# A change to a kernel

A Trainium2 kernel in raw Bass. Each change is traced through the code before it is run; then its result is given, and at the end why.

## The inputs

From the reference program:

~~~python
D_MODEL = 1024
BATCH = 1
SEQ = 256
DEPTH = 2
N_EVEN = (DEPTH + 1) // 2
N_ODD = DEPTH // 2
EPS = 1e-6
GLA_HEADS = 4
GLA_DK = 64
GLA_DV = 128
GLA_RANK = 16
GLA_TAU = 16.0
GLA_CHUNK = 64
GLA_QK = GLA_HEADS * GLA_DK
GLA_V = GLA_HEADS * GLA_DV
SWA_HEADS = 8
SWA_KV_HEADS = 2
SWA_HEAD_DIM = 64
SWA_GROUP = SWA_HEADS // SWA_KV_HEADS
WINDOW = 128
SWA_BLOCK = 128
SWA_Q = SWA_HEADS * SWA_HEAD_DIM
SWA_KV = SWA_KV_HEADS * SWA_HEAD_DIM
N_BUCKETS = 32
MAX_DISTANCE = 128
IN_SPLITS = (GLA_QK, GLA_QK, GLA_V, GLA_V, GLA_RANK, SWA_Q, SWA_KV, SWA_KV)
IN_COLS = GLA_QK + GLA_QK + GLA_V + GLA_V + GLA_RANK + SWA_Q + SWA_KV + SWA_KV
MIX_OUT = GLA_V + SWA_Q
POOL_WINDOWS = (2, 4, 8, 16)
POOL_GROUP = D_MODEL // 4
D_FF = 4 * D_MODEL
DEPTH_2 = 1
PLE_DIM = 256
MOBA_HEADS = 8
MOBA_HEAD_DIM = D_MODEL // 16
MOBA_WIDTH = MOBA_HEADS * MOBA_HEAD_DIM
MOBA_BLOCK = 256
MOBA_TOPK = 3
MOBA_Q_CHUNK = 64
RET_HEADS = 4
RET_HEAD_DIM = D_MODEL // 8
RET_CHUNK = 256
def setup_inputs(seed=0):
    out = dict(first_inputs(seed))
    for name, value in second_inputs(seed + 1).items():
        if name != "x":
            out[name + "_2"] = value
    return out
def setup_inputs(seed=0):
    import zlib
    import numpy as np
    out = dict(_drawn_inputs(seed))
    spreads = {}
    factors = {'gla_b_gate': 6.075,
     'gla_norm_w': 5.666,
     'attn_sinks': 8.0,
     'attn_norm_2': 3.161,
     'ret_norm_2': 7.448,
     'ffn_norm_2': 11.904,
     'conv_b_2': 31.371,
     'ple_norm_2': 200.0,
     'final_norm_2': 23.822,
     'p_2': 8.0,
     'w_ple_2': 8.0,
     'w_ple_gate_2': 8.0}
    for name, (base, spread) in spreads.items():
        noise = np.random.default_rng([zlib.crc32(name.encode()), seed]).standard_normal(out[name].shape)
        drawn = base * np.exp(spread * noise) if base else spread * noise
        out[name] = __import__('jax').numpy.asarray(drawn.astype(out[name].dtype))
    for name, factor in factors.items():
        out[name] = (out[name] * factor).astype(out[name].dtype)
    return out
~~~

## The kernel

This version passes the check below. Parts that the changes do not touch are left out, as marked.

~~~python
from contextlib import ExitStack
import concourse.bass as bass
from concourse import mybir
P = 128
F32 = mybir.dt.float32
F32R = mybir.dt.float32r
I32 = mybir.dt.int32
ALU = mybir.AluOpType
ACT = mybir.ActivationFunctionType
AX_X = mybir.AxisListType.X
S = 256
D = 1024
DT = D // P
COLS = 256
KT = 8
RAW = 4
FF = 4096
FF2 = 2816
F2T = FF2 // P
# ... lines 20 to 26 stand in the diff
ADA_SLOT = [1 if f >= ADA_E else f % 3 for f in range(96)]
ADA_LOADS = [sum(ADA_SLOT[e] == ADA_SLOT[f] and e not in ADA_EARLY for e in range(f + 1)) for f in range(96)]
def ada_before(f):
    return max(e for e in range(f) if ADA_SLOT[e] == ADA_SLOT[f] and e not in ADA_EARLY) + 1
HEADS_GLA = 4
HEADS = 8
NEG = -1e30
HANKEL = 384
POOL_PAD = 16
N_ATTN, N_OUT = 0, 9
# ... lines 37 to 43 left out
C_ID, C_ANTI, C_HOT, C_MASK, C_DIST, C_DECAY, C_CNT = 0, 128, 256, 384, 512, 768, 1792
C_ALL = C_CNT + 4 * POOL_PAD
V_NORM, V_ADAB, V_FINAL, V_ATTN2, V_FFN2, V_PLE2, V_FINAL2 = 0, 32, 128, 136, 144, 152, 160
V_RET, V_PSCALE, V_CONVB, V_GLAW, V_BGATE, V_CONVW, V_C = 168, 172, 180, 202, 203, 205, 271
V_ALL = 279
# ... lines 49 to 53 left out
class Chain:
    def __init__(self, eng, sem):
        self.eng, self.sem, self.count, self.looped = eng, sem, 0, 0
    def __call__(self, ins):
        self.count += 1
        ins.then_inc(self.sem, 1)
        self.eng.wait_ge(self.sem, self.looped + self.count)
def build(nc, x, c, norm_w, ada_w, ada_b, attn_w_in, gla_w_gate, gla_b_gate, gla_norm_w, attn_sinks,
          attn_w_out, rel_bias, pool_w, pool_scale, mlp_w1, mlp_w2, final_norm_w, p_2, attn_norm_2,
          w_in_2, ret_norm_2, w_out_2, ffn_norm_2, w_up_2, w_gate_2, conv_w_2, conv_b_2, w_down_2,
          ple_norm_2, w_ple_2, w_ple_gate_2, final_norm_2, shape_consts, out):
    scratch = nc.dram_tensor("bias_rows", [HEADS, HANKEL], F32)
    def k_major(w):
        return w.rearrange("(t p) n -> p t n", p=P)
    w_in = k_major(attn_w_in[0])
# ... lines 69 to 79 left out
    ATTN_COLS = (2064, 1552, 0, 256, 1808, 512, 768, 1024, 1280)
    GLR_COL = 1536
    ctx = ExitStack()
    with ctx:
# ... lines 84 to 99 left out
        HN = [sb(f"HN{s}", [P, 2, S]) for s in range(2)]
# ... lines 101 to 104 left out
        ones = sb("ones", [P, P])
# ... lines 106 to 108 left out
        C = sb("C", [P, C_DECAY + 4 * POOL_PAD])
        V = sb("V", [P, V_ALL])
        c_silu = sb("c_silu", [P, DT])
        c_tmp = sb("c_tmp", [P, DT])
# ... lines 113 to 120 left out
        with ExitStack() as att:
# ... lines 122 to 127 left out
            PR = sb("PR", [P, 2, 2, S], F32, att)
# ... lines 129 to 142 left out
            rb = sb("rb", [32, HEADS], F32, att)
# ... lines 144 to 150 left out
        with ExitStack() as gated:
            f_hi = sb("f_hi", [P, F2T, S], F32R, gated)
            f_lo = sb("f_lo", [P, F2T, S], F32R, gated)
# ... lines 154 to 162 left out
        pool_squares = (sq_sum, sq, *HN)
# ... lines 164 to 166 left out
        def sums_of(m, part):
            return late_acc if m == 3 or (m, part) == (2, GATE) else ada_acc
# ... lines 169 to 173 left out
        x_rows = wide[:, 0:4, :].rearrange("p (k a) b -> p k (a b)", k=2)
        hankel = MIX
        t8 = SS[0:HEADS, :, :, :].rearrange("p a b s -> p (a b s)")[:, 0:HANKEL]
        vrows = PR[:, 0, :, :].rearrange("p a s -> p (a s)").rearrange("p (n s) -> p n s", n=4)
        ident, anti = C[:, C_ID:C_ID + P], C[:, C_ANTI:C_ANTI + P]
        chunk_mask = C[:, C_MASK:C_MASK + P].bitcast(I32)
        C_CNT_AT = C_DECAY
# ... lines 181 to 187 left out
        V4r = GE[:, :, :].rearrange("p t s -> p (t s)").rearrange("p (k f) -> p k f", k=2)
        DECAY = GV[:, :, :].rearrange("p a (b c) -> p (a b) c", c=S)
        G = [ctx.enter_context(nc.psum_tensor(f"G{n}", [P, 512], F32)) for n in range(4)]
        A = [ctx.enter_context(nc.psum_tensor(f"A{n}", [P, 512], F32)) for n in range(4)]
        def halves(bank):
# ... lines 193 to 200 stand in the diff
        early_full = sems(*(f"early_full{n}" for n in range(8)))
        hi_done, lo_done, block_used, ada_used = sems("hi_done", "lo_done", "block_used", "ada_used")
        g_free = sems(*(f"g_free{n}" for n in range(4)))
        a_full = sems(*(f"a_full{n}" for n in range(4)))
        a_free = sems(*(f"a_free{n}" for n in range(4)))
        down_half, down_free0, down_free1 = sems("down_half", "down_free0", "down_free1")
        dve_step, act_step, pe_step = sems("dve_step", "act_step", "pe_step")
        norm_ready, hhi_ready, h_ready, ssq_ready, rstd_ready, ms5_scaled = sems(
            "norm_ready", "hhi_ready", "h_ready", "ssq_ready", "rstd_ready", "ms5_scaled")
        e5_hi, e5_ready = sems("e5_hi", "e5_ready")
        pool_done = sem("pool_done")
        acc_clear, mod_ready, setup_ready, c_sigmoid = sems("acc_clear", "mod_ready", "setup_ready", "c_sigmoid")
        g_split, g_ready, max_ready, prob_ready, prob_scaled, mix_ready = sems(
            "g_split", "g_ready", "max_ready", "prob_ready", "prob_scaled", "mix_ready")
        z_ready, decay_ready, exp_ready, gla_ready, osq_ready, ors_ready = sems(
            "z_ready", "decay_ready", "exp_ready", "gla_ready", "osq_ready", "ors_ready")
        vt_ready, am_clear, st_first, silu_exp = sems("vt_ready", "am_clear", "st_first", "silu_exp")
        uhi_ready, u_ready, pool_normed, pool_shifted, pool_squared = sems(
            "uhi_ready", "u_ready", "pool_normed", "pool_shifted", "pool_squared")
        conv_ready, gelu_ready, fhi_ready, f_ready = sems("conv_ready", "gelu_ready", "fhi_ready", "f_ready")
        e6_hi, e6_ready, x_ready = sems("e6_hi", "e6_ready", "x_ready")
        phi_ready, ple_done, token_ms, token_rstd, rows_dve, rows_act = sems(
            "phi_ready", "ple_done", "token_ms", "token_rstd", "rows_dve", "rows_act")
        fin2_in, gate_half, row_ready, row_squared = sems("fin2_in", "gate_half", "row_ready", "row_squared")
# ... lines 225 to 230 left out
                take(f"scores{r}{v}", v % 2)
            if 1 <= v <= ATT_UNITS:
                take(f"turned{r}{v - 1}", 2)
            if v >= 2:
                take(f"att_out{r}{v - 2}", 3)
# ... lines 236 to 244 stand in the diff
                (1, (S0[1], S0[3], "gs0", S0[5], S0[7], "gm1")),
                (2, ("glr", "gate0a", *T0[0:3], "kend", *T0[3:5], "ds0", T0[5], "go1", *T0[6:8])),
                (3, ("vt", "logits", "gate0b", *V0[0:2], "gs1", *V0[2:4], "ds1", "ds2", *V0[4:8]))):
            for name in names:
                take(name, bank)
        take_each(("scale1a", 3), ("scale1b", 0), ("shift1a", 1), ("shift1b", 3), ("ms1", 2), ("gate1", 3),
# ... lines 251 to 256 left out
        take_each(*((f"rs{h}", h % 2) for h in range(4)))
        take_each(("ro0", 2), ("ro1", 3), ("rm0", 0), ("rm1", 1), ("rv0", 2), ("rv1", 3), ("ms6", 2),
                  ("rows0", 2), ("rows1", 3), ("rows2", 2), ("ms7", 3), ("rows3", 2))
        def bank_empty(pe, name):
            bank, before = USE[name]
            if before:
                pe.wait_ge(a_free[bank], before)
            return A[bank]
        def bank_done(name, ins):
            ins.then_inc(a_full[USE[name][0]], 1)
        def bank_full(eng, name):
            bank, before = USE[name]
            eng.wait_ge(a_full[bank], before + 1)
            return A[bank]
        def bank_read(name, ins):
            ins.then_inc(a_free[USE[name][0]], 1)
        def bank_was_read(eng, name):
            bank, before = USE[name]
            eng.wait_ge(a_free[bank], before + 1)
        PARTS = ("shift", "scale", "gate")
# ... lines 277 to 281 left out
        @block.sync
        def _(sp):
            def load(n, src, i=0):
                if n >= RAW:
                    sp.wait_ge(lo_done, n - RAW + 1 + i * 4)
# ... lines 287 to 292 stand in the diff
                at = 0
                for vec in (final_norm_w, attn_norm_2, ffn_norm_2, ple_norm_2, final_norm_2, ret_norm_2,
                            pool_scale, conv_b_2, gla_norm_w, gla_b_gate):
                    flat = vec if len(vec.shape) == 1 else vec.rearrange("a d -> (a d)")
                    r = flat.rearrange("(t p) -> t p", p=P)
# ... lines 298 to 307 stand in the diff
                             ).then_inc(small_in, 16)
# ... lines 309 to 319 stand in the diff
                    load(N_OUT + j, w_out1[:, :, j * COLS:(j + 1) * COLS])
                for layer in range(2):
                    with sp.Fori(0, 4) as i:
                        for j in range(4):
                            load(N_UP[layer] + j, w_up1[layer][:, :, bass.ds(i * 4 * COLS + j * COLS, COLS)], i)
                    with sp.Fori(0, 4) as i:
                        for j in range(4):
                            load(N_DOWN[layer] + j,
                                 w_down1[layer][:, j * KT:(j + 1) * KT, bass.ds(i * COLS, COLS)], i)
                    if layer == 0:
                        load(N_POOL, w_pool)
                for j in range(14):
                    load(N_IN2 + j, w_in2[:, :, j * COLS:(j + 1) * COLS])
                    if j == 4:
                        sp.wait_ge(h_ready, 4 * SPLIT["n5"] + 1)
                        sp.dma_start(DECAY, shape_consts[:, C_DECAY:C_CNT].rearrange(
                            "p (h s) -> p h s", h=4)).then_inc(decay_in, 16)
                    if j == 5:
                        sp.wait_ge(h_ready, 4 * SPLIT["n5"] + 4)
                        sp.dma_start(p_rows[:, :, :], p_2[0, 0].rearrange("(k p) d -> p k d", p=P)
                                     ).then_inc(p_in, 16)
                sp.wait_ge(lo_done, N_PLE - RAW + 1)
                sp.dma_start(raw[N_PLE % RAW][:, :, :].rearrange("p (k g) n -> p k (g n)", k=2), w_ple
                             ).then_inc(raw_full[N_PLE % RAW], 16)
                for j in range(4):
                    load(N_OUT2 + j, w_out2[:, :, j * COLS:(j + 1) * COLS])
                with sp.Fori(0, 5) as i:
                    for j in range(4):
                        w = w_up2 if j % 2 == 0 else w_gate2
                        load(N_FFN + j, w[:, :, bass.ds(i * 2 * COLS + (j // 2) * COLS, COLS)], i)
                for j in (20, 21):
                    w = w_up2 if j % 2 == 0 else w_gate2
                    load(N_FFN + j, w[:, :, 10 * COLS:11 * COLS])
                sp.wait_ge(e6_ready, 4)
                sp.dma_start(FIN2[:, :], bass.AP(final_norm_2.tensor, final_norm_2.offset, [[0, P], [1, D]])
                             ).then_inc(fin2_in, 16)
                for g in range(4):
                    for j in range(3):
                        load(N_FDOWN + 3 * g + j,
                             w_down2[:, j * KT:j * KT + FDOWN_KT[j], g * COLS:(g + 1) * COLS])
                for j in range(4):
                    load(N_PLEG + j, w_pleg[:, :, j * COLS:(j + 1) * COLS])
                for k, done in ((1, rows_dve), (0, rows_act)):
                    sp.wait_ge(done, 1)
                    sp.dma_start(out[0, k * P:(k + 1) * P, :], orow[:, k, :]).then_inc(out_done, 16)
                sp.wait_ge(out_done, 32)
        @block.gpsimd
        def _(pool):
            def load(f, m, k, part):
                pool.dma_start(ada_raw[ADA_SLOT[f]][:, :], ada[m][:, k, part * D:(part + 1) * D]).then_inc(
# ... lines 370 to 377 stand in the diff
                    continue
                if f >= 9:
                    pool.wait_ge(ada_used, ada_before(f))
                load(f, 0, k, part)
            for f in range(ADA_B, ADA_C):
                pool.wait_ge(ada_used, ada_before(f))
                load(f, 1, (f - ADA_B) // 2, (SCALE, SHIFT)[f % 2])
                if f == 28:
                    bank_was_read(pool, "kend")
                    pool.memset(AM, 0.0).then_inc(am_clear, 1)
            def load_at(f, m, part, i):
                pool.dma_start(ada_raw[ADA_SLOT[f]][:, :],
                               ada[m][:, bass.ds(i, 1), part * D:(part + 1) * D].rearrange(
                                   "p a n -> p (a n)")).then_inc(ada_full[ADA_SLOT[f]], 16)
            THIRDS = (((1, GATE), (2, SCALE), (2, SHIFT)), ((2, GATE), (3, SCALE), (3, SHIFT)))
            for q, (m, part) in enumerate(THIRDS[0]):
                pool.wait_ge(ada_used, ada_before(ADA_C + q))
                load(ADA_C + q, m, 0, part)
            bank_was_read(pool, "shift1b")
            pool.memset(ada_acc[:, :, :], 0.0)
            pool.memset(late_acc[:, :, :], 0.0).then_inc(acc_clear, 1)
            with pool.Fori(1, DT) as i:
                for q, (m, part) in enumerate(THIRDS[0]):
                    pool.wait_ge(ada_used, i * 3 + (ADA_C + q - 2))
                    load_at(ADA_C + q, m, part, i)
            with pool.Fori(0, DT) as i:
                for q, (m, part) in enumerate(THIRDS[1]):
                    pool.wait_ge(ada_used, i * 3 + (ADA_D + q - 2))
                    load_at(ADA_D + q, m, part, i)
            bank_was_read(pool, "gate2")
            pool.memset(late_acc[:, GATE, :], 0.0).then_inc(acc_clear, 1)
            with pool.Fori(0, DT) as i:
                pool.wait_ge(ada_used, i + ADA_E)
                load_at(ADA_E, 3, GATE, i)
        @block.tensor
        def _(pe):
# ... lines 414 to 423 left out
            def feature_tile(n, dst, cols, kts, hi, lo, start=True, stop=True, split=None):
                for a, (kb, ka) in enumerate(kts):
# ... lines 426 to 487 left out
            def mean_square(norm, squares=sq_sum):
                pe.wait_ge(ssq_ready, SQUARES[norm])
                dst = bank_empty(pe, f"ms{norm}")
                for m in range(2):
                    last = pe.matmul(dst[:, 0:S], ones[:, :], squares[:, m, :], start=m == 0, stop=m == 1)
                bank_done(f"ms{norm}", last)
            def turn_sums(m, name, blocks):
                part = PARTS.index(name)
                for half in range(2):
                    dst = bank_empty(pe, f"{name}{m}{'ab'[half]}")
                    pe.wait_ge(ada_used, blocks)
                    for t in range(4):
                        at = (4 * half + t) * P
                        last = pe.transpose(dst[:, t * P:(t + 1) * P], sums_of(m, part)[:, part, at:at + P],
                                            ident)
                    bank_done(f"{name}{m}{'ab'[half]}", last)
            def add_sums(m, name, blocks):
                part = PARTS.index(name)
                dst = bank_empty(pe, f"{name}{m}")
                pe.wait_ge(ada_used, blocks)
                for t in range(DT):
                    last = pe.matmul(dst[:, t:t + 1], sums_of(m, part)[:, part, t * P:(t + 1) * P],
                                     ones[:, 0:1], start=True, stop=True)
                bank_done(f"{name}{m}", last)
            def scale_and_shift(m):
                for name in ("scale", "shift"):
                    turn_sums(m, name, {1: ADA_C, 3: ADA_E}[m])
            def scores(r, v):
                hp, b = v // 2, v % 2
                dst = halves(bank_empty(pe, f"scores{r}{v}"))
# ... lines 518 to 525 left out
                bank_done(f"scores{r}{v}", last)
            def turned(r, w):
                pe.wait_ge(prob_scaled, ATT_UNITS * r + w + 1)
                dst = bank_empty(pe, f"turned{r}{w}")
                for e in range(2):
                    for k in range(w % 2 + 1):
                        at = (2 * e + k) * P
                        last = pe.transpose(dst[:, at:at + P], PR[:, w % 2, e, k * P:k * P + P], ident)
                bank_done(f"turned{r}{w}", last)
            def weighted(r, w):
                hp, b = w // 2, w % 2
                bank_was_read(pe, f"turned{r}{w}")
                dst = bank_empty(pe, f"att_out{r}{w}")
                for e in range(2):
                    col = (2 * hp + e) * 64 if r else hp // 2 * 64
                    for k in range(b + 1):
                        last = pe.matmul(dst[64 * e:64 * e + 64, 0:P], V4[:, k, col:col + 64],
                                         PT[:, w % 2, 2 * e + k, :], start=k == 0, stop=k == b)
                bank_done(f"att_out{r}{w}", last)
            def attention(r, v):
                if v < ATT_UNITS:
                    scores(r, v)
                if 1 <= v <= ATT_UNITS:
# ... lines 549 to 579 stand in the diff
            dst = bank_empty(pe, "glr")
            for t in range(DT):
                last = product(dst[0:16, 0:S], g_hi[:, t, :], g_lo[:, t, :], h_hi[:, t, :], h_lo[:, t, :],
                               t == 0, t == DT - 1)
            bank_done("glr", last)
            pe.wait_ge(vt_ready, 1)
            dst = bank_empty(pe, "vt")
            for k in range(2):
                last = pe.transpose(dst[:, k * P:k * P + P], VT[:, k * P:k * P + P], ident)
            bank_done("vt", last)
            feature_block(1, 1)
            bank_was_read(pe, "glr")
            dst = bank_empty(pe, "logits")
# ... lines 593 to 595 left out
            bank_done("logits", last)
# ... lines 597 to 602 left out
            turn_sums(0, "gate", ADA_B)
# ... lines 604 to 615 left out
            dst = bank_empty(pe, "kend")
            for m in range(2):
                for k in range(2):
                    at = (2 * m + k) * P
                    last = pe.transpose(dst[:, at:at + P], KE[:, m, k * P:k * P + P], ident)
            bank_done("kend", last)
# ... lines 622 to 624 left out
            for k in range(2):
                dst = bank_empty(pe, f"gs{k}")
# ... lines 627 to 641 left out
            def increments(name, steps):
                dst = bank_empty(pe, name)
                for a, (m, ch) in enumerate(steps):
                    rows = slice(64 * (ch % 2), 64 * (ch % 2) + 64)
# ... lines 646 to 715 left out
            for k, squares in enumerate((sq_sum, sq)):
                pe.wait_ge(ssq_ready, SQUARES[1] - 1 + k)
# ... lines 718 to 762 left out
            for j in range(3, 14):
# ... lines 764 to 773 left out
                if j == 12:
                    pe.wait_ge(p_in, 16)
# ... lines 776 to 862 left out
            def gate_block(j):
                n = N_PLEG + j
                block_ready(n)
                for k in range(2):
                    u = U_PLEG + 2 * j + k
                    g_empty(u)
                    last = token_tile(n, G[u % 4][:, 0:COLS], k, slice(0, COLS))
# ... lines 870 to 874 left out
            for ks in (range(6), range(6, 8)):
                for k in range(2):
                    toks = slice(k * P, k * P + P)
                    for t in ks:
                        if k == 0 and t % 2 == 0:
                            pe.wait_ge(h_ready, 4 * SPLIT["n7"] + t // 2 + 1)
                        o, wh, wl = G[(U_PLEG + k) % 4][:, 0:COLS], w_hi[n % 2][:, t, :], w_lo[n % 2][:, t, :]
# ... lines 882 to 886 left out
                if ks[0] == 0:
                    pe.wait_ge(ssq_ready, SQUARES[7])
                    sums = bank_empty(pe, "ms7")
                    for k in range(2):
                        for m in range(2):
                            last = pe.matmul(sums[:, k:k + 1], sq_sum[:, m, k * P:k * P + P], ones[:, 0:1],
                                             start=m == 0, stop=m == 1)
                    bank_done("ms7", last)
# ... lines 895 to 898 left out
        def _(dve):
            chain = Chain(dve, dve_step)
            ada_at = [0]
            def split_lo(n, i=0):
                k = k_tiles(n)
                dve.wait_ge(hi_done, n + 1 + i * 4)
                dve.tensor_tensor(w_lo[n % 2][:, 0:k, :], raw[n % RAW][:, 0:k, :],
                                  w_hi[n % 2][:, 0:k, :].bitcast(F32), ALU.subtract).then_inc(lo_done, 1)
            def ada_sum(f, m, k, part, i=0):
# ... lines 908 to 910 left out
                    dve.wait_ge(early_full[n], 16)
                else:
                    src = ada_raw[ADA_SLOT[f]][:, :]
                    dve.wait_ge(ada_full[ADA_SLOT[f]], 16 * ADA_LOADS[f] + i * 32)
                acc = sums_of(m, part)[:, part, :]
                if m < 2 and k == 0 and part != GATE or f == 2 * DT:
                    dve.tensor_scalar(acc, src, c_silu[:, 0:1], None, ALU.mult).then_inc(ada_used, 1)
                    return
                since = (3 if ADA_C <= f < ADA_E else 1 if f >= ADA_E or 2 * DT <= f < ADA_B else 2)
                step = 2 if f >= ADA_E else 6
                dve.wait_ge(ada_used, f - since + 1 + i * step)
                dve.scalar_tensor_tensor(out=acc, in0=src, scalar=c_silu[:, bass.ds(i * 2 + k, 1)], in1=acc,
                                         op0=ALU.mult, op1=ALU.add).then_inc(ada_used, 1)
            def ada_next(count):
                for f in range(ada_at[0], ada_at[0] + count):
                    if f < ADA_B:
                        part, k = first_block(f)
                        ada_sum(f, 0, k, part)
                    else:
                        ada_sum(f, 1, (f - ADA_B) // 2, (SCALE, SHIFT)[f % 2])
                ada_at[0] += count
            THIRDS = (((1, GATE), (2, SCALE), (2, SHIFT)), ((2, GATE), (3, SCALE), (3, SHIFT)))
            def ada_pair(layer, n, i):
                m, part = THIRDS[layer][n % 3]
                ada_sum((ADA_C, ADA_D)[layer] + n, m, n // 3, part, i)
            def part(m, name):
                at = PARTS.index(name) * DT
                b = V_ADAB + 3 * DT * m + at
                if f"{name}{m}" in USE:
                    src = bank_full(dve, f"{name}{m}")
                    ins = dve.tensor_tensor(MOD[:, m, at:at + DT], src[:, 0:DT], V[:, b:b + DT], ALU.add)
                    bank_read(f"{name}{m}", ins)
                    bank_was_read(dve, f"{name}{m}")
                    return None
                for half in "ab":
                    src = bank_full(dve, f"{name}{m}{half}")
                    t = 4 * "ab".index(half)
                    ins = dve.tensor_reduce(part_sums[:, t:t + 4],
                                            src[:, :].rearrange("p (t k) -> p t k", t=4), AX_X, ALU.add)
                    bank_read(f"{name}{m}{half}", ins)
                    bank_was_read(dve, f"{name}{m}{half}")
                return dve.tensor_tensor(MOD[:, m, at:at + DT], part_sums[:, :], V[:, b:b + DT], ALU.add)
            def factor(m):
                return dve.scalar_tensor_tensor(out=GAIN[:, m, :], in0=MOD[:, m, DT:2 * DT], scalar=1.0,
                                                in1=V[:, DT * m:DT * (m + 1)], op0=ALU.add, op1=ALU.mult)
            def modulation(m):
                chain(part(m, "scale"))
                factor(m)
                part(m, "shift").then_inc(mod_ready, 1)
                dve.wait_ge(mod_ready, m + (m < 2))
            ssq = [0]
            def add_squares(t, first):
                into = sq_sum if first else sq
                ins = dve.tensor_tensor(into[:, :, :], X[:, t:t + 2, :], X[:, t:t + 2, :], ALU.mult)
                if not first:
                    chain(ins)
                    ins = dve.tensor_tensor(sq_sum[:, :, :], sq_sum[:, :, :], sq[:, :, :], ALU.add)
                ins.then_inc(ssq_ready, 1)
                ssq[0] += 1
                dve.wait_ge(ssq_ready, ssq[0])
# ... lines 971 to 990 left out
            def residual_tile(phase, n, g, m, gate, i=0):
# ... lines 992 to 998 left out
                if gate is None:
                    part = HN[0][:, m, :]
                    dve.tensor_tensor(part, A[m][:, 0:S], rstd[:, :], ALU.mult).then_inc(free, 1)
# ... lines 1002 to 1015 left out
                dve.tensor_tensor(sq_sum[:, m, :], sq_sum[:, m, :], sq[:, m, :], ALU.add
                                  ).then_inc(ssq_ready, 1)
# ... lines 1018 to 1029 left out
            def norm(split, k, gain, shift=None, roots=rstd, before_last=None):
                dve.wait_ge(rstd_ready, k + 1)
                for p in range(5):
# ... lines 1033 to 1043 left out
                    if p >= 1:
                        dve.wait_ge(norm_ready, 4 * NORMED[split] + p)
                        low_pair(split, p - 1, HN[(p - 1) % 2][:, :, :], shift=shift)
# ... lines 1047 to 1049 left out
            def biased(r, v):
                hp, b = v // 2, v % 2
                keys = S if b else P
                src = halves(bank_full(dve, f"scores{r}{v}"))
                s = SS[:, v % 2, :, 0:keys]
                bank_read(f"scores{r}{v}",
                          dve.tensor_tensor(s, src[:, :, 0:keys],
                                            BIAS[:, 2 * hp:2 * hp + 2, S - keys:S], ALU.add))
                bank_was_read(dve, f"scores{r}{v}")
# ... lines 1059 to 1074 left out
            def attended(r, v):
                t, b = v // 2 + (0 if r else 4), v % 2
                src = bank_full(dve, f"att_out{r}{v}")
                bank_read(f"att_out{r}{v}", dve.tensor_copy(MIX[:, t, b * P:b * P + P], src[:, 0:P]))
# ... lines 1079 to 1086 left out
            dve.memset(ones[:, :], 1.0)
            dve.memset(eps6[:, :], EPS)
            dve.memset(eps5[:, :], GN_EPS)
            dve.memset(one[:, :], 1.0)
            dve.memset(reset[:, :], 1.0)
            dve.memset(ST[:, :, :, :], 0.0)
# ... lines 1093 to 1118 stand in the diff
            split_lo(2)
            ada_next(5)
            for q in range(4):
                bank_was_read(dve, f"flip{q}")
            dve.wait_ge(small_in, 48)
            biased(0, 0)
            split_lo(3)
            scaled(0, 0)
            biased(0, 1)
            dve.wait_ge(z_ready, 1)
            chain(dve.scalar_tensor_tensor(out=GZ, in0=GZ, scalar=0.0, in1=GA, op0=ALU.min,
                                           op1=ALU.subtract))
            chain(dve.tensor_scalar(GZ, GZ, 1.0 / 16.0, None, ALU.mult))
# ... lines 1132 to 1134 left out
            chain(part(0, "gate"))
# ... lines 1136 to 1138 left out
            ada_next(1)
# ... lines 1140 to 1147 left out
            ada_next(2)
            split_lo(6)
            biased(0, 4)
            ada_next(1)
            scaled(0, 4)
            dve.wait_ge(am_clear, 1)
            for k in range(2):
                src = bank_full(dve, f"gs{k}")
                bank_read(f"gs{k}", dve.copy_predicated(AM[:, k, :, :], spread(chunk_mask, 4),
                                                        src[:, :].rearrange("p (h s) -> p h s", h=4)))
            ada_next(1)
            split_lo(7)
            biased(0, 5)
            ada_next(2)
            scaled(0, 5)
            ada_next(1)
            def increments(name, at, m, ch):
                src = bank_full(dve, name)
# ... lines 1166 to 1173 left out
            def gate_of(n):
# ... lines 1175 to 1179 left out
                dve.tensor_tensor(g, halves(G[n % 4]), e, ALU.mult).then_inc(g_free[n % 4], 1)
# ... lines 1181 to 1284 left out
            for g in range(5):
                if g < 4:
# ... lines 1287 to 1298 left out
                    count = spread(C[:, C_CNT_AT + g * POOL_PAD:C_CNT_AT + (g + 1) * POOL_PAD], 2)
# ... lines 1300 to 1345 left out
            dve.wait_ge(decay_in, 16)
# ... lines 1347 to 1476 left out
        def _(act):
            chain = Chain(act, act_step)
            def split_hi(n, i=0):
                k = k_tiles(n)
                act.wait_ge(raw_full[n % RAW], 16 * (n // RAW + 1) + i * 16)
                if n >= 2:
                    act.wait_ge(block_used, n - 1 + i * 4)
                act.activation(w_hi[n % 2][:, 0:k, :], raw[n % RAW][:, 0:k, :], ACT.Copy
                               ).then_inc(hi_done, 1)
            def root(norm):
                src = bank_full(act, f"ms{norm}")
                bank_read(f"ms{norm}", act.activation(ln_ms[:, :], src[:, 0:S], ACT.Ln, bias=eps6[:, 0:1],
                                                      scale=1.0 / D))
                bank_was_read(act, f"ms{norm}")
                act.activation(rstd[:, :], ln_ms[:, :], ACT.Exp, scale=-0.5).then_inc(rstd_ready, 1)
            def high_norm(split, shift=None, before_last=None):
                for p in range(4):
# ... lines 1494 to 1499 left out
                    else:
                        for m in range(2):
                            t = 2 * p + m
                            ins = act.activation(h_hi[:, t, :], src[:, m, :], ACT.Identity,
                                                 bias=shift[:, t:t + 1])
# ... lines 1505 to 1508 left out
            def leave(n, u, dst, scale=1.0):
                act.wait_ge(block_used, n + 1)
                act.activation(dst, halves(G[u % 4]), ACT.Copy, scale=scale).then_inc(g_free[u % 4], 1)
            def silu_parts(n, u, sigmoid, plain):
                act.wait_ge(block_used, n + 1)
                act.activation(plain, halves(G[u % 4]), ACT.Copy)
                act.activation(sigmoid, halves(G[u % 4]), ACT.Sigmoid).then_inc(g_free[u % 4], 1)
            def prob_turned(r, w):
                src = bank_full(act, f"turned{r}{w}")
                dst = PT[:, w % 2, :, :].rearrange("p (e k) s -> p e k s", e=2)[:, :, 0:w % 2 + 1, :]
                bank_read(f"turned{r}{w}", act.activation(
# ... lines 1520 to 1532 left out
            def attended(v):
                t, b = v // 2 + 4, v % 2
                src = bank_full(act, f"att_out0{v}")
                bank_read(f"att_out0{v}", act.activation(MIX[:, t, b * P:b * P + P], src[:, 0:P], ACT.Copy))
# ... lines 1537 to 1541 left out
            def head_roots(names, eps, roots):
                for m, name in enumerate(names):
                    src = bank_full(act, name)
                    bank_read(name, act.activation(roots[m], halves(src), ACT.Ln, bias=eps[:, 0:1],
                                                   scale=1.0 / P))
# ... lines 1547 to 1565 stand in the diff
            act.wait_ge(block_used, 1)
            act.activation(VT, G[0][:, S:2 * S], ACT.Copy).then_inc(vt_ready, 1)
            act.activation(K4[:, 0, :], G[0][:, 0:S], ACT.Copy)
            act.activation(K4[64:128, 1, :], G[0][0:64, 0:S], ACT.Copy)
            act.activation(K4[0:64, 1, :], G[0][64:128, 0:S], ACT.Copy).then_inc(g_free[0], 1)
            split_hi(2)
            src = bank_full(act, "glr")
            bank_read("glr", act.activation(GL[:, :], src[0:16, 0:S], ACT.Copy))
            src = bank_full(act, "vt")
            bank_read("vt", act.activation(V4[:, :, 0:P], src[:, 0:2 * P].rearrange("p (k f) -> p k f", k=2),
                                           ACT.Copy))
            leave(1, 1, Q4[:, 0:2, :], 0.125)
            split_hi(3)
            probs(0, 0)
            src = bank_full(act, "logits")
            for m in range(2):
                act.activation(GZ[:, m, :], halves(src)[:, m, :], ACT.Identity,
                               bias=V[:, V_BGATE + m:V_BGATE + m + 1])
            for m in range(2):
                ins = act.activation(GA[:, m, :], halves(src)[:, m, :], ACT.Abs,
                                     bias=V[:, V_BGATE + m:V_BGATE + m + 1])
            bank_read("logits", ins)
            bank_was_read(act, "logits")
            chain(act.activation(GA, GA, ACT.Exp, scale=-1.0))
# ... lines 1590 to 1592 left out
            split_hi(4)
# ... lines 1594 to 1596 left out
            act.activation(ENB, GB, ACT.Exp, scale=-1.0)
            for m in range(2):
                for ch in range(4):
                    toks = slice(ch * 64, ch * 64 + 64)
                    ins = act.activation(KE[:, m, toks], GB[:, m, toks], ACT.Exp, scale=-1.0,
# ... lines 1602 to 1607 left out
            split_hi(5)
# ... lines 1609 to 1665 left out
            act.wait_ge(ssq_ready, SQUARES[1] - 1)
            act.activation(sq[:, :, :], X[:, 6:8, :], ACT.Square).then_inc(ssq_ready, 1)
            split_hi(N_OUT + 5)
            root(1)
            act.wait_ge(mod_ready, 2)
            high_norm("n1", MOD[:, 1, 0:DT])
            def mlp(layer):
# ... lines 1673 to 1687 left out
                with act.Fori(0, 4) as i:
                    for j in range(4):
                        if layer and j == 3:
                            for m in range(2):
                                act.wait_ge((down_free0, down_free1)[m], i + 7)
                                at = bass.ds(i * 2 + m, 1)
                                act.activation(e_hi[:, at, :].rearrange("p a s -> p (a s)"),
                                               X[:, at, :].rearrange("p a s -> p (a s)"), ACT.Identity,
                                               scale=gain5[:, at]).then_inc(e5_hi, 1)
# ... lines 1697 to 1716 left out
            act.wait_ge(mod_ready, 3)
# ... lines 1718 to 1723 left out
            act.activation(rstd5[:, :], ln_ms5[:, :], ACT.Exp, scale=-0.5).then_inc(rstd_ready, 1)
# ... lines 1725 to 1731 left out
            for j in range(3, 14):
# ... lines 1733 to 1741 left out
                if j == 12:
                    src = bank_full(act, "pt")
                    act.activation(p_hi, halves(src), ACT.Copy).then_inc(phi_ready, 1)
# ... lines 1745 to 1819 left out
            def gate(j, k):
# ... lines 1821 to 1827 left out
                act.activation(SG[j % 2][:, k, :], G[u % 4][:, 0:COLS], ACT.Sigmoid,
                               scale=t_rstd7[:, k:k + 1]).then_inc(g_free[u % 4], 1)
# ... lines 1830 to 1882 left out
def kernel(**inputs):
# ... lines 1884 to 1889 left out
    for name in [*_INS, "shape_consts"]:
        a = _np.ascontiguousarray(inputs[name]) if name in inputs else shape_constants()
        arrays[f"in_{name}_dram"] = a
        args.append(nc.dram_tensor(f"in_{name}_dram", a.shape, _mybir.dt.from_np(a.dtype), kind="ExternalInput").ap())
    for i, (shape, dtype) in enumerate(_OUTS):
        dt = _mybir.dt.from_np(_np.dtype(dtype))
        args.append(nc.dram_tensor(f"out_{i}_dram", shape, dt, kind="ExternalOutput").ap())
# ... lines 1897 to 1900 left out
~~~

## The check

Each version is built for the chip and then run in the instruction-level simulator with its race detector on. The run must end, and the outputs must be finite and agree with the reference within bounds. A version can fail by a data race, a semaphore race, a deadlock, NaN or inf, wrong values, a read of memory that it has not written, or a refusal by the build. The simulator fills memory that was never written with NaN and refuses most reads of bytes that still belong to an earlier tile.

## Change 1, to the kernel above

~~~diff
--- before.py
+++ after.py
@@ -20,7 +20,7 @@
 EPS = 1e-6
 GN_EPS = 1e-5
 def first_block(t):
-    return ((1, 0)[t % 2], t // 2) if t < 2 * DT else (2, t - 2 * DT)
+    return (1, 0, 2)[t // DT], t % DT
 SHIFT, SCALE, GATE = 0, 1, 2
 ADA_B, ADA_C, ADA_D, ADA_E = 24, 40, 64, 88
 ADA_EARLY = (3, 4, 5, 6, 7, 8, 19, 20)
@@ -193,8 +193,8 @@
             return bank[:, :].rearrange("p (t s) -> p t s", t=2)
         def sems(*names):
             return [sem(n) for n in names]
-        consts_in, vecs_in, x_in, small_in, glr_in, table_out, table_in, decay_in, p_in, out_done = sems(
-            "consts_in", "vecs_in", "x_in", "small_in", "glr_in", "table_out", "table_in", "decay_in",
+        c_in, consts_in, vecs_in, x_in, small_in, glr_in, table_out, table_in, decay_in, p_in, out_done = sems(
+            "c_in", "consts_in", "vecs_in", "x_in", "small_in", "glr_in", "table_out", "table_in", "decay_in",
             "p_in", "out_done")
         raw_full = sems(*(f"raw_full{n}" for n in range(RAW)))
         ada_full = sems(*(f"ada_full{n}" for n in range(3)))
@@ -236,9 +236,9 @@
         def take_each(*names):
             for name, bank in names:
                 take(name, bank)
-        take_each(("vecs", 0), ("table", 1), ("x0", 2), ("x1", 3), ("x2", 0), ("x3", 1), ("flip0", 2),
-                  ("flip1", 3), ("flip2", 0), ("flip3", 1), ("ms0", 2), ("scale0a", 3), ("scale0b", 0), ("shift0a", 1),
-                  ("shift0b", 2))
+        take_each(("c", 1), ("vecs", 0), ("table", 1), ("x0", 2), ("x1", 3), ("x2", 0), ("x3", 1),
+                  ("ms0", 2), ("scale0a", 3), ("scale0b", 0), ("flip0", 1), ("flip1", 2), ("flip2", 3), ("flip3", 0),
+                  ("shift0a", 1), ("shift0b", 2))
         S0, T0, V0 = ([f"{name}0{v}" for v in range(ATT_UNITS)] for name in ("scores", "turned", "att_out"))
         for bank, names in (
                 (0, (S0[0], S0[2], S0[4], S0[6], "go0", "gm0")),
@@ -287,6 +287,8 @@
                 sp.dma_start(raw[n % RAW][:, 0:k_tiles(n), :], src).then_inc(raw_full[n % RAW], 16)
             with nc.allow_non_contiguous_dma(reason="weight blocks"):
                 sp.dma_start(C[:, 0:C_DECAY], shape_consts[:, 0:C_DECAY]).then_inc(consts_in, 16)
+                sp.dma_start(vrows[0:DT, 3, :], c[0].rearrange("(t p) -> t p", p=P)).then_inc(c_in, 16)
+                sp.dma_start(x_rows, x[0].rearrange("(k p) d -> p k d", p=P)).then_inc(x_in, 16)
                 sp.dma_start(C[:, C_DECAY:], shape_consts[:, C_CNT:C_ALL]).then_inc(consts_in, 16)
                 rows = [(norm_w.rearrange("l s (t p) -> (l s t) p", p=P), 32, 0, 0),
                         (ada_b.rearrange("l s (t p) -> (l s t) p", p=P), 96, 0, 32)]
@@ -298,10 +300,8 @@
                     rows.append((r, r.shape[0], 1, at))
                     at += r.shape[0]
                 rows.append((conv_w_2[0].rearrange("j (t p) -> (j t) p", p=P), 3 * F2T, 2, 0))
-                rows.append((c[0].rearrange("(t p) -> t p", p=P), DT, 3, 0))
                 for r, count, slot, at in rows:
                     sp.dma_start(vrows[at:at + count, slot, :], r).then_inc(vecs_in, 16)
-                sp.dma_start(x_rows, x[0].rearrange("(k p) d -> p k d", p=P)).then_inc(x_in, 16)
                 sp.dma_start(rb[:, :], rel_bias).then_inc(small_in, 16)
                 sp.dma_start(w_gla[:, :], gla_w_gate[0]).then_inc(small_in, 16)
                 sp.dma_start(sinks[:, :], bass.AP(attn_sinks.tensor, attn_sinks.offset, [[0, P], [1, HEADS]])
@@ -309,11 +309,13 @@
                 sp.dma_start(g_raw[:, :, :], w_in[:, :, GLR_COL:GLR_COL + 16]).then_inc(glr_in, 16)
                 bank_was_read(sp, "table")
                 sp.dma_start(scratch.ap(), t8[:, :]).then_inc(table_out, 16)
+                load(N_ATTN, w_in[:, :, ATTN_COLS[0]:ATTN_COLS[0] + COLS])
                 sp.wait_ge(table_out, 16)
+                sp.wait_ge(ada_used, 10)
                 sp.dma_start(hankel[:, :, :],
                              bass.AP(scratch, 0, [[1, P], [HANKEL, HEADS], [1, S]])).then_inc(table_in, 16)
-                for j, col in enumerate(ATTN_COLS):
-                    if 1 <= j < RAW:
+                for j, col in enumerate(ATTN_COLS[1:], 1):
+                    if j < RAW:
                         sp.wait_ge(ada_used, (14, 16, 16)[j - 1])
                     load(N_ATTN + j, w_in[:, :, col:col + COLS])
                 for j in range(4):
@@ -370,8 +372,6 @@
                     ada_full[ADA_SLOT[f]], 16)
             for f in range(3 * DT):
                 part, k = first_block(f)
-                if f == 3:
-                    pool.wait_ge(vecs_in, 16 * 14)
                 if f in ADA_EARLY:
                     n = ADA_EARLY.index(f)
                     pool.dma_start(early[n], ada[0][:, k, part * D:(part + 1) * D]).then_inc(early_full[n], 16)
@@ -549,31 +549,43 @@
                     turned(r, v - 1)
                 if v >= 2:
                     weighted(r, v - 2)
-            pe.wait_ge(consts_in, 32)
-            pe.wait_ge(vecs_in, 16 * 14)
+            pe.wait_ge(consts_in, 16)
+            pe.wait_ge(c_in, 16)
+            bank_done("c", pe.transpose(bank_empty(pe, "c")[:, 0:DT], vrows[0:DT, 3, :], C[0:DT, C_ID:C_ID + DT]))
+            def turn_x(q):
+                dst = bank_empty(pe, f"x{q}")
+                for t in range(2):
+                    for k in range(2):
+                        last = pe.transpose(dst[:, t * S + k * P:t * S + k * P + P],
+                                            x_rows[:, k, (2 * q + t) * P:(2 * q + t + 1) * P], ident)
+                bank_done(f"x{q}", last)
+            pe.wait_ge(x_in, 16)
+            turn_x(0)
+            turn_x(1)
+            pe.wait_ge(vecs_in, 16 * 13)
             dst = bank_empty(pe, "vecs")
-            for slot, count, at in ((0, P, 0), (1, 77, 128), (2, 3 * F2T, V_CONVW), (3, DT, V_C)):
+            for slot, count, at in ((0, P, 0), (1, 77, 128), (2, 3 * F2T, V_CONVW)):
                 last = pe.transpose(dst[:, at:at + count], vrows[0:count, slot, :],
                                     C[0:count, C_ID:C_ID + count])
             bank_done("vecs", last)
             pe.wait_ge(small_in, 48)
             bank_done("table", pe.matmul(bank_empty(pe, "table")[0:HEADS, 0:P], rb[:, :],
                                          C[0:32, C_HOT:C_HOT + P], start=True, stop=True))
-            pe.wait_ge(x_in, 16)
+            turn_x(2)
+            turn_x(3)
+            dst = bank_empty(pe, "ms0")
             for q in range(4):
-                dst = bank_empty(pe, f"x{q}")
-                for t in range(2):
-                    for k in range(2):
-                        last = pe.transpose(dst[:, t * S + k * P:t * S + k * P + P],
-                                            x_rows[:, k, (2 * q + t) * P:(2 * q + t + 1) * P], ident)
-                bank_done(f"x{q}", last)
+                pe.wait_ge(ssq_ready, q + 1)
+                for m in range(2):
+                    last = pe.matmul(dst[:, 0:S], ones[:, :], pool_squares[q][:, m, :],
+                                     start=q == 0 and m == 0, stop=q == 3 and m == 1)
+            bank_done("ms0", last)
+            turn_sums(0, "scale", DT)
             pe.wait_ge(table_in, 16)
             for q in range(4):
                 dst = bank_empty(pe, f"flip{q}")
                 bank_done(f"flip{q}", pe.matmul(halves(dst), anti, hankel[:, 2 * q:2 * q + 2, :],
                                                 start=True, stop=True))
-            mean_square(0)
-            turn_sums(0, "scale", 2 * DT - 1)
             turn_sums(0, "shift", 2 * DT)
             feature_block(0, 0, split="n0")
             pe.wait_ge(g_ready, 1)
@@ -1093,26 +1105,30 @@
             dve.memset(t8[:, :], NEG).then_inc(setup_ready, 1)
             dve.wait_ge(setup_ready, 1)
             chain(dve.memset(reset[:, :].rearrange("p (c j) -> p c j", j=64)[:, :, 0:1], 0.0))
+            dve.wait_ge(c_sigmoid, 1)
+            src = bank_full(dve, "c")
+            ins = dve.tensor_tensor(c_silu[:, :], c_tmp[:, :], src[:, 0:DT], ALU.mult)
+            bank_read("c", ins)
+            bank_was_read(dve, "c")
+            ada_next(5)
             src = bank_full(dve, "vecs")
-            bank_read("vecs", dve.tensor_copy(V[:, :], src[:, 0:V_ALL]))
+            bank_read("vecs", dve.tensor_copy(V[:, 0:V_C], src[:, 0:V_C]))
             src = bank_full(dve, "table")
             bank_read("table", dve.tensor_copy(t8[:, P:2 * P], src[0:HEADS, 0:P]))
             bank_was_read(dve, "vecs")
             dve.tensor_tensor(final_sq[:, :], V[:, V_FINAL:V_FINAL + DT], V[:, V_FINAL:V_FINAL + DT], ALU.mult)
             dve.tensor_tensor(gain5[:, :], V[:, V_FINAL:V_FINAL + DT], V[:, V_ATTN2:V_ATTN2 + DT], ALU.mult)
-            dve.wait_ge(c_sigmoid, 1)
-            chain(dve.tensor_tensor(c_silu[:, :], c_tmp[:, :], V[:, V_C:V_C + DT], ALU.mult))
-            for t in range(2 * DT):
-                ada_next(1)
-                if t % 2 and 3 <= t < 11:
-                    q = (t - 3) // 2
-                    bank_was_read(dve, f"x{q}")
-                    add_squares(2 * q, q == 0)
+            ada_next(7)
             dve.wait_ge(g_split, 1)
             dve.tensor_tensor(g_lo[:, :, :], g_raw[:, :, :], g_hi[:, :, :].bitcast(F32), ALU.subtract
                               ).then_inc(g_ready, 1)
+            chain(part(0, "scale"))
+            factor(0)
             split_lo(0)
-            modulation(0)
+            ada_next(4)
+            part(0, "shift").then_inc(mod_ready, 1)
+            dve.wait_ge(mod_ready, 1)
+            ssq[0] = 4
             norm("n0", 0, GAIN[:, 0, :], MOD[:, 0, 0:DT])
             split_lo(1)
             ada_next(3)
@@ -1547,19 +1563,20 @@
                 for m, name in enumerate(names):
                     bank_was_read(act, name)
                     act.activation(roots[m], roots[m], ACT.Exp, scale=-0.5).then_inc(ors_ready, 1)
-            bank_was_read(act, "vecs")
-            act.activation(c_tmp[:, :], V[:, V_C:V_C + DT], ACT.Sigmoid).then_inc(c_sigmoid, 1)
+            src = bank_full(act, "c")
+            act.activation(c_tmp[:, :], src[:, 0:DT], ACT.Sigmoid).then_inc(c_sigmoid, 1)
             act.preload_act_table_set(ROOTS)
             for q in range(4):
                 src = bank_full(act, f"x{q}")
+                act.activation(pool_squares[q][:, :, :], halves(src), ACT.Square).then_inc(ssq_ready, 1)
                 bank_read(f"x{q}", act.activation(X[:, 2 * q:2 * q + 2, :], halves(src), ACT.Copy))
             act.wait_ge(glr_in, 16)
             act.activation(g_hi[:, :, :], g_raw[:, :, :], ACT.Copy).then_inc(g_split, 1)
+            split_hi(0)
+            root(0)
             for q in range(4):
                 src = bank_full(act, f"flip{q}")
                 bank_read(f"flip{q}", act.activation(BIAS[:, 2 * q:2 * q + 2, :], halves(src), ACT.Copy))
-            split_hi(0)
-            root(0)
             act.wait_ge(mod_ready, 1)
             high_norm("n0", MOD[:, 0, 0:DT])
             split_hi(1)
~~~

### Trace

1. The hunks in order.
 - `first_block` now gives scale for f 0–7, shift for 8–15, gate for 16–23. It drives the loads and sums into `ada_acc`.
 - A new semaphore `c_in` is added.
 - Bank order: `c` takes bank 1 first, and the `flip` names move behind `scale0a`/`scale0b`.
 - Sync queue: `c` and `x` rows load early, `vecs_in` drops to 13 loads, `load(N_ATTN)` moves up, and `ada_used` 10 gates the hankel load.
 - Gpsimd: the `vecs_in` wait at f 3 goes.
 - PE: `c` transpose, `turn_x`, `ms0` from four square tiles, scale sums after DT blocks, flips later.
 - DVE: `c_silu` from PSUM, `ada_next` in runs 5, 7, 4, and `modulation(0)` split into parts.
 - ACT: sigmoid from PSUM, squares into `pool_squares`, `split_hi(0)` and `root(0)` ahead of the flips.

2. `first_block`. Old order for t < 16: t=0 (1,0), t=1 (0,0), t=2 (1,1), t=3 (0,1), so scale and shift alternated. New order: t=0 (1,0), t=1 (1,1), ..., t=7 (1,7), t=8 (0,0), t=15 (0,7), t=16 (2,0). All 24 pairs appear once. Gpsimd and `ada_next` both call the function, so tile and accumulator agree.

3. First terms. `if m < 2 and k == 0 and part != GATE or f == 2 * DT` takes the plain multiply at f=0 (scale), f=8 (shift) and f=16 (gate). Each accumulator is therefore written before it is read; no stale data there.

4. Later terms. `in1=acc` and `out=acc`, so a block reads what the previous block of the same part wrote. Who was that previous block? Under the old order it was f-2; now it is f-1 for f 1–7 and 9–15. The wait is `dve.wait_ge(ada_used, f - since + 1 + i * step)`, with `since = (3 if ADA_C <= f < ADA_E else 1 if f >= ADA_E or 2 * DT <= f < ADA_B else 2)`. The diff leaves this line alone.
 - f=1: since is 2, and the wait is `ada_used >= 0`, met at once. It reads `ada_acc[:, SCALE, :]`, written by f=0, whose completion would be `ada_used` 1.
 - f=4: the wait is 3, met when f 0, 1 and 2 have completed. f=3 wrote the same row and would be count 4.
 - f=15: the wait is 14, while f=14 is count 15.
 - f=17: since is 1, the wait is 17, and f=16 is complete. The gate run is right.

5. Can another wait order f-1 before f? Each block also waits for its data.
 - For f=1, `ada_full[1]` counts a load that gpsimd issues with no `ada_used` wait, since only `f >= 9` waits.
 - For early blocks it is `early_full[n]`, a DMA completion unrelated to the sum in the printed lines.
 - For f=12, slot 0, the earlier holder is f=9, so the load waits on `ada_used` 10, below the 12 that f=11 would give.
 - Lines 908–910 are left out, but they sit before the early-block wait and belong to source selection; the accumulator wait is printed.
 Within `ada_next(5)` f 0–4 follow one another with no other instruction from the helper. So no printed wait covers the pair.

6. Does the engine's queue order the two? The Trainium skill's VectorE page states that the DRAIN does not make a same-engine read-after-write safe: a `tensor_copy` reading the tail of the tile just written saw stale columns without a semaphore. The kernel itself agrees: `since` is 1 where gate blocks follow one another, and `Chain` waits after each dependent step. The pair f=0, f=1 is thus an unordered write and read of the same 1024 columns, and the f=1 write over the f=0 write is unordered as well.

7. The rest, for an earlier failure. Bank 1: `c` is read by ACT (`ACT.Sigmoid`, `c_sigmoid`) and then by DVE after `dve.wait_ge(c_sigmoid, 1)`. Only DVE increments `a_free` once, and `table` waits for that. `c_silu` is complete before `ada_next(5)` because of `bank_was_read(dve, "c")`. No conflict.

8. Could the new waits form a cycle? The sync queue waits for `ada_used` 10. DVE reaches 12 after `table`, which needs `small_in` 48 and `vecs_in` 13*16, and those loads stand earlier on the sync queue. The vecs count is 13: 2 named rows, 10 in the loop, 1 `conv_w_2`. That matches. `scale0a` needs `ada_used` 8 and bank 3 free of `x1`. DVE then holds at `part(0, "scale")` having summed 12 blocks. `split_lo(0)` needs `hi_done` 1 from ACT, whose `split_hi(0)` needs raw block 0, issued before the hankel wait. `shift0a` follows `flip0` on bank 1, and ACT reaches the flips after `root(0)`. No cycle appears.

9. `ms0`: ACT writes the four `pool_squares` tiles with `ssq_ready` 1–4, and PE waits `q + 1` before each pair. Start is at the first matmul and stop at the last, in bank 2 after `x0`. PE works on bank 2 while ACT reads banks 3, 0 and 1, so the banks differ. `ssq[0] = 4` keeps DVE's later counts. `HN` is rewritten by `norm`, which waits for `rstd_ready`, behind the matmuls. This closes.

10. `V[:, 0:V_C]` leaves the last 8 columns unwritten. The printed readers of `V_C` are replaced by the `c` bank, and the factor and bias columns lie below 271. `factor(0)` comes after `chain(part(0, "scale"))`, so its MOD operand is complete. Whether `raw[0]` shares bytes with the early tiles rests on left-out lines.

11. Weighing. The accumulator hazard occurs at the second block on every schedule, and no line closes it. Whatever values the simulator computes, the race detector should report the unordered pair on `ada_acc` near the start. Nothing printed points to a build refusal or a deadlock ahead of it. The forecast is a data race on VectorE between consecutive scale blocks.

Verdict before the run: it fails with a data race (chance of passing: 6 in 100).

### Result

The version failed with a semaphore race.

~~~text
SemaphoreRace: PE (I-567) waits for semaphore $101 consts_in >= 16, which can be met by SP (I-52) (incremented it to 16) and also by SP (I-55) (incremented it to 32): on hardware the wait may pass after either.
~~~

## Trying a fix

PE's `pe.wait_ge(consts_in, 16)` can be met by SP's load of `C[:, 0:C_DECAY]` (I-52), or by the load of `C[:, C_DECAY:]` (I-55), which the message puts at 32. Neither load waits for the other. Change 1 lowered PE's wait from 32 to 16 while both loads still count into `consts_in`. The early transposes need only the first load. The second needs another counter and a wait before its `C_CNT_AT` readers. `vecs_in` suits: PE can wait for 13 row loads plus this one, 16 * 14, before the `vecs` transposes, and DVE follows through that bank. Step 4's separate accumulator fault also stands: same-part blocks below `ADA_B` are now neighbours, so `since` must be 1 there.

~~~diff
--- before.py
+++ after.py
@@ -290,5 +290,5 @@
                 sp.dma_start(vrows[0:DT, 3, :], c[0].rearrange("(t p) -> t p", p=P)).then_inc(c_in, 16)
                 sp.dma_start(x_rows, x[0].rearrange("(k p) d -> p k d", p=P)).then_inc(x_in, 16)
-                sp.dma_start(C[:, C_DECAY:], shape_consts[:, C_CNT:C_ALL]).then_inc(consts_in, 16)
+                sp.dma_start(C[:, C_DECAY:], shape_consts[:, C_CNT:C_ALL]).then_inc(vecs_in, 16)
                 rows = [(norm_w.rearrange("l s (t p) -> (l s t) p", p=P), 32, 0, 0),
                         (ada_b.rearrange("l s (t p) -> (l s t) p", p=P), 96, 0, 32)]
@@ -563,5 +563,5 @@
             turn_x(0)
             turn_x(1)
-            pe.wait_ge(vecs_in, 16 * 13)
+            pe.wait_ge(vecs_in, 16 * 14)
             dst = bank_empty(pe, "vecs")
             for slot, count, at in ((0, P, 0), (1, 77, 128), (2, 3 * F2T, V_CONVW)):
@@ -929,5 +929,5 @@
                     dve.tensor_scalar(acc, src, c_silu[:, 0:1], None, ALU.mult).then_inc(ada_used, 1)
                     return
-                since = (3 if ADA_C <= f < ADA_E else 1 if f >= ADA_E or 2 * DT <= f < ADA_B else 2)
+                since = (3 if ADA_C <= f < ADA_E else 1 if f >= ADA_E or f < ADA_B else 2)
                 step = 2 if f >= ADA_E else 6
                 dve.wait_ge(ada_used, f - since + 1 + i * step)
~~~

`consts_in` now receives one increment of 16, and PE waits for all 14 `vecs_in` loads, so neither wait has a second way to pass. Blocks 1–7 and 9–15 wait for the block before them, already issued on VectorE, so no cycle arises. The remaining risk is a left-out line that waits for `consts_in` 32, or shared bytes among `raw[0]`, `HN` and the early tiles. The printed bank orders and counts agree, so a pass is likely. Chance of passing: 84 in 100.

The patched version passed the check.

The run confirms that the patched version passes the simulator check; it was not run on a chip. The patch cures both faults and keeps the early `c` and `x` work. It orders slightly more than change 1 did: the `vecs` transposes now also wait for the tail of `C`, which they do not read. The `since` hunk follows from the code, but no run tested either it or the counter move alone. The printed lines show no further place to mend.

## Why change 1 failed

A wait for at least a count is safe against an increment that it did not count when that increment is ordered after the wait, or after the increments that the wait counted. The tail load of `C` is ordered after neither. The Trainium skill's DMA page supports this: with two DMAs in flight on one semaphore, the later one's engine completions can fill the count before the earlier has landed. Before the change, PE's threshold was the total of both loads, so it could be met only when both had landed.

On hardware too, this count alone does not prove that the first load has landed. The `c` transpose takes its identity from `C[0:DT, C_ID:C_ID + DT]`, which that load writes. PE also waits for `c_in`, whose load is issued later on the same queue, and no run shows whether a chip would read stale bytes there.

The trace in hindsight. No step visited `pe.wait_ge(consts_in, 16)`. Step 1 listed `c_in` and the drop of `vecs_in` to 13 but omitted the lower `consts_in` threshold, and step 8 recounted only `vecs_in`. The printed sync queue has two `.then_inc(consts_in, 16)`, so a partial threshold over two unordered loads was visible. Step 11 ruled out only a build refusal or a deadlock ahead of the accumulator hazard, and its forecast that the data race would be the fault reported was wrong: this PE wait gates the `c` transpose, on which `c_silu` and every accumulator sum depend.

The hazard in steps 4 to 6 does follow from the printed code. The patched version does not have it, and it keeps `since` at 2 for the alternating f 24 to 39. Likely the checker would have reported it next; that fault alone was not run. In the kernel before the change, alternating scale and shift made `since` 2 correct.

To carry over. When a change lowers a DMA wait's threshold or splits a group of loads, list every increment of that semaphore. Check that each increment which the wait does not count is ordered after the wait, or after the increments that the wait counts; otherwise count it in the threshold or give it another semaphore.
